# A change to a kernel

A Trainium2 kernel in Tile. Each change is traced through the code before it is run; then its result is given, and at the end why.

## The inputs

From the reference program:

~~~python
D_MODEL = 1024
BATCH = 1
SEQ = 256
DEPTH = 2
GRID_W = 64
CTX_LEN = 256
RET_HEADS = 4
RET_HD = 128
RET_W = RET_HEADS * RET_HD
RET_CHUNK = 128
RET_GN_EPS = 1e-5
NA_HEADS = 8
NA_HD = 64
NA_W = NA_HEADS * NA_HD
NA_KR_MAX = 8
NA_KC = 16
MIX_W = RET_W + NA_W
IN_W = 4 * RET_W + 3 * NA_W
RWKV_HD = 64
RWKV_HEADS = D_MODEL // RWKV_HD
DECAY_LORA = 64
AAA_LORA = 64
GATE_LORA = 160
RWKV_GN_EPS = 64e-5
FFN_HIDDEN = 2816
N_EXPERTS = 8
TOP_K = 2
EXPERT_HIDDEN = 3584
N_EVEN = (DEPTH + 1) // 2
N_ODD = DEPTH // 2
ROPE_BASE = 10000.0
NORM_EPS = 1e-6
F32 = jnp.float32
kernel_name = 'hybrid_retention_natten_rwkv7_moe_dit'
~~~

The reference program's inputs, by name, type and shape:

~~~text
x: float32 [1, 256, 1024]
c: float32 [1, 1024]
ctx: float32 [1, 256, 1024]
c_ctx: float32 [1024]
ada_w: float32 [2, 1024, 6144]
ada_b: float32 [2, 6144]
norm_mix_w: float32 [2, 1024]
norm_ffn_w: float32 [2, 1024]
ev_w_in: float32 [1, 1024, 3584]
ev_ret_decay_f: float32 [1, 4]
ev_ret_decay_b: float32 [1, 4]
ev_ret_gn_w: float32 [1, 512]
ev_na_qn_w: float32 [1, 64]
ev_na_kn_w: float32 [1, 64]
ev_na_rpb: float32 [1, 8, 15, 31]
ev_w_out: float32 [1, 1024, 1024]
ev_ffn_w13: float32 [1, 1024, 5632]
ev_ffn_w2: float32 [1, 2816, 1024]
od_mu: float32 [1, 6, 1024]
od_w_rkv: float32 [1, 3, 1024, 1024]
od_w0: float32 [1, 2, 1024]
od_w1: float32 [1, 2, 1024, 64]
od_w2: float32 [1, 2, 64, 1024]
od_a0: float32 [1, 2, 1024]
od_a1: float32 [1, 2, 1024, 64]
od_a2: float32 [1, 2, 64, 1024]
od_g1: float32 [1, 1024, 160]
od_g2: float32 [1, 160, 1024]
od_k_k: float32 [1, 1024]
od_k_a: float32 [1, 1024]
od_r_k: float32 [1, 1024]
od_ln_w: float32 [1, 1024]
od_ln_b: float32 [1, 1024]
od_w_o: float32 [1, 1024, 1024]
od_router: float32 [1, 1024, 8]
od_moe_w13: float32 [1, 8, 1024, 7168]
od_moe_w2: float32 [1, 8, 3584, 1024]
~~~

## The kernel

This version passes the check below. Parts that the changes do not touch are left out, as marked.

~~~python
from contextlib import ExitStack
import concourse.bass as bass
import concourse.tile as tile
from concourse import mybir
from concourse._compat import with_exitstack
F32 = mybir.dt.float32
F32R = mybir.dt.float32r
BF16 = mybir.dt.bfloat16
I32 = mybir.dt.int32
AF = mybir.ActivationFunctionType
ALU = mybir.AluOpType
AX = mybir.AxisListType
PSUM = bass.MemoryType.PSUM
D = 1024
KC = 8
ADA_PE = (4, 5, 6)
NTOK = 512
LAT = 256
FFC = 22
NE = 8
EH = 3584
# ... lines 22 to 28 stand in the diff
VOFF, NV = {}, 0
for _n, _w in _VCOLS:
    VOFF[_n] = NV
    NV += _w
_CCOLS = [("ident", 128), ("blkones", 128), ("iota", 128), ("tri", 128), ("mask", 256), ("reset", 512),
          ("tokcol", 8)]
COFF, NC_A = {}, 0
for _n, _w in _CCOLS:
# ... lines 37 to 43 left out
class Plan:
    def __init__(self, bufs):
        self.bufs, self.units, self.count = bufs, [], {}
        self.written, self.readers, self.users = {}, {}, {}
    def new(self, tag):
        n = self.count[tag] = self.count.get(tag, -1) + 1
        return tag, n
    def add(self, eng, cost, fn, r=(), w=(), mb=0, after=()):
# ... lines 52 to 74 left out
        after = [[] for _ in range(n)]
# ... lines 76 to 85 left out
        at, start, on = [0.0] * n, [0.0] * n, [None] * n
# ... lines 87 to 99 left out
        for _ in range(n):
# ... lines 101 to 135 left out
def body(ctx: ExitStack, tc: tile.TileContext, A, out, dbg=None):
    nc = tc.nc
    V, S, G, T = nc.vector, nc.scalar, nc.gpsimd, nc.tensor
    cp = ctx.enter_context(tc.tile_pool(name="cp", bufs=1))
    wps = ExitStack()
    wq = {}
    def open_weights(raw, w, **kw):
        wq["raw"], wq["w"] = raw, w
        wq["p"] = wps.enter_context(tc.tile_pool(name="wp", bufs=4, side="right", **kw))
    open_weights(3, 3)
    ps = ctx.enter_context(tc.tile_pool(name="ps", bufs=8, space=PSUM))
    def bank(name="bank"):
        return ps.tile([128, 512], F32, tag="bank", name=name)
# ... lines 149 to 153 left out
    sT = sp.tile([128, 2, D], F32, name="sT")
    nc.sync.dma_start(sT.rearrange("p a b -> p (a b)"),
                      bass.AP(tensor=A["cb"].tensor, offset=A["cb"].offset, ap=[[0, 128], [1, 2 * D]]))
    scol = sp.tile([128, KC, 2], F32, name="scol")
    nc.scalar.dma_start(scol, A["cbc"])
    vec = cp.tile([128, NV], F32, name="vec")
    nc.scalar.dma_start(vec, A["vec"])
    S.activation(sT, sT, AF.Silu)
    S.activation(scol, scol, AF.Silu)
    cst = cp.tile([128, NC_A], F32, name="cst")
# ... lines 164 to 166 left out
    def ccol(name, a=0, b=None):
        o = COFF[name]
        w = dict(_CCOLS)[name]
        return cst[:, o + a:o + (w if b is None else b)]
    ident = ccol("ident")
    blkones = ccol("blkones")
    ones = cp.tile([128, 128], F32, name="ones")
    V.memset(ones, 1.0)
    mhalf = cp.tile([128, 1], F32, name="mhalf")
    V.memset(mhalf, -0.5)
    eps6 = cp.tile([128, 4], F32, name="eps6")
    V.memset(eps6[:, 0:1], 1e-6)
    V.memset(eps6[:, 1:2], 1e-5)
    V.memset(eps6[:, 2:3], 64e-5)
# ... lines 181 to 194 stand in the diff
    def split(src, shape, tag, eng=None, bufs=None, pool=None, n=None):
        pool = pool or wq["p"]
        hi = pool.tile(shape, F32R, tag=tag + "h", name=tag + "h", bufs=bufs)
        lo = pool.tile(shape, F32R, tag=tag + "l", name=tag + "l", bufs=bufs)
        if n is not None:
            hi, lo = hi[:, :n], lo[:, :n]
        S.copy(hi, src)
        (eng or V).tensor_sub(lo, src, hi.bitcast(F32))
        return hi, lo
    def mm3(dst, ah, al, bh, bl, start, stop):
        T.matmul(dst, ah, bh, start=start, stop=False)
        T.matmul(dst, ah, bl, start=False, stop=False)
        T.matmul(dst, al, bh, start=False, stop=stop)
    late = []
    fill = {"ada": [], "n": -4}
    def run_late():
        if late:
            late.pop(0)()
# ... lines 213 to 215 left out
    def ws_split(raw, j, kn=KC, eng=None):
        return split(raw[:, j * kn * 128:(j + 1) * kn * 128].rearrange("p (k m) -> p k m", k=kn), [128, kn, 128], "w",
                     bufs=wq["w"], eng=eng)
    def ws_linear(blocks, rhs, n, evac, per_block=2, kn=KC, eng=None, between=None, pre=()):
# ... lines 220 to 246 left out
    mcol = {}
    for l in range(2):
        for s in range(2):
            mcol[l, s] = cp.tile([128, 48], F32, name=f"mcol{l}{s}")
    acol = {}
    def ada_block(l, b, ctx_too):
        raw = load_raw(A["ada"][l, b])
# ... lines 254 to 262 left out
    def ada_block_pe(i):
        raw = load_raw(A["adac"][i]).rearrange("p (k m) -> p k m", k=KC)
# ... lines 265 to 270 left out
        def add():
            for s in range(2):
                for j in range(2):
                    S.activation(mcol[0, s][:, c + j:c + j + 1], b[:, 2 * j + s:2 * j + s + 1], AF.Identity,
                                 bias=vcol("ada_b0", c + j))
        return add
    def rsqrt_small(a):
        G.tensor_tensor(a, a, mhalf.to_broadcast([128, a.shape[1]]), op=ALU.pow)
# ... lines 279 to 296 left out
    def norm_mod(pool, l, which, n, hf=None, ssq=None, lo_eng=None, each=None):
# ... lines 298 to 300 left out
        sh = [mcol[l, s][:, 3 * which * 8:(3 * which + 1) * 8] for s in range(ns)]
# ... lines 302 to 304 left out
        for k in range(KC):
# ... lines 306 to 309 left out
            if hf is None:
                f = pool.tile([128, NTOK], F32, tag="tmp", name="nf", bufs=5)
                dst = [f[:, s * LAT:(s + 1) * LAT] for s in range(ns)]
            else:
                dst = hf(k)
            for s in range(ns):
                S.activation(dst[s], t[:, s * LAT:(s + 1) * LAT], AF.Identity,
                             bias=sh[s][:, k:k + 1])
# ... lines 318 to 335 left out
    hp = l0.enter_context(tc.tile_pool(name="hp", bufs=1))
    with tc.tile_pool(name="st", bufs=1) as wq["rp"]:
# ... lines 338 to 350 left out
        raw = load_raw(A["w_rq"][0])
        pre = [ws_split(raw, j, eng=G) for j in range(2)]
        wq["rp"] = rp0
        hh, hl = norm_mod(hp, 0, 0, NTOK, ssq=ssq, lo_eng=lambda k: G if k % 2 else V)
    del wq["rp"]
    wq["raw"] = 3
    at = ExitStack()
# ... lines 358 to 374 left out
    def ev_rqk(which):
        def f(m, b):
            sc = 1.0 if which == 0 else 128.0 ** -0.5
# ... lines 378 to 412 left out
        two = []
        return f
    def tm_linear(name, dst, between=None):
        banks = [bank("tm") for _ in range(4)]
        for kh in range(2):
# ... lines 418 to 453 left out
        S.activation(e1, dc[0], AF.Exp, scale=lg[:, h:h + 1])
        S.activation(e2, dc[1], AF.Exp, scale=lg[:, 4 + h:5 + h])
# ... lines 456 to 463 left out
    def retention(h):
# ... lines 465 to 474 left out
        for seg in range(2):
            o = seg * LAT
            sc = bank("sc")
# ... lines 478 to 489 left out
        yb, cb2 = bank("yb"), bank("cr")
# ... lines 491 to 522 left out
        S.activation(f, yt, AF.Copy, scale=vcol("gnw", h))
# ... lines 524 to 548 left out
    def attention(hp2, hh2, seg):
# ... lines 550 to 558 left out
        if seg == 0:
            bias = w2t("bias").rearrange("p (a b) -> p a b", a=2)
# ... lines 561 to 593 left out
    def residual(l, gate, n, ssq=None):
# ... lines 595 to 609 left out
    ws_linear(wblocks("w_outa", 0, 2), lambda k: mix[k], NTOK, residual(0, 2, NTOK), per_block=4, kn=4,
              between=att_tick)
# ... lines 612 to 618 left out
    hh, hl = norm_mod(hp, 0, 1, NTOK, ssq=ssq)
# ... lines 620 to 622 left out
    for gi, gk in enumerate((8, 8, 6)):
        hid = []
# ... lines 625 to 645 left out
    pp = pa.enter_context(tc.tile_pool(name="pp", bufs=1, side="right", reuse_waits="tile"))
    open_weights(3, 4, reuse_waits="tile")
    NP, NG = 2, 4
# ... lines 649 to 680 left out
    def mixed(s, k, n, tag, bufs, pool, eng=None):
# ... lines 682 to 689 left out
    def k_outer(ap, s, nm, n):
        raw = load_raw(ap, nm * 1024)
        ws = [split(raw[:, j * 1024:(j + 1) * 1024].rearrange("p (k m) -> p k m", k=KC), [128, KC, 128], "w",
# ... lines 693 to 710 left out
        S.activation(kr, b, AF.Copy, scale=vcol("k_k", m))
# ... lines 712 to 724 left out
        raw = load_raw(A["wk"][b])
# ... lines 726 to 731 left out
        V.scalar_tensor_tensor(x2, x2, 0.5, hv[k], op0=ALU.mult, op1=ALU.subtract)
# ... lines 733 to 738 left out
    late.extend([ev_later(m, kb[m]) for m in range(4)])
# ... lines 740 to 749 left out
    rts = [xs[1][:, p] for p in range(KC)]
# ... lines 751 to 762 left out
    open_weights(2, 2, reuse_waits="tile")
    rw = ExitStack()
    rw.enter_context(tc.manual_schedule())
    gp_ = rw.enter_context(tc.tile_pool(name="gp", bufs=1, reuse_waits="tile"))
    bs, pr = ExitStack(), ExitStack()
    rp = pr.enter_context(tc.tile_pool(name="rp", bufs=1, reuse_waits="tile"))
    pools = {}
    SPLIT = ("wh", "wl", "ogh", "ogl", "wah", "wal", "wbh", "wbl", "hth", "htl")
    M = gp_.tile([128, 2, 8, NP, CH], F32, name="M")
# ... lines 772 to 775 left out
    og = xs[1]
    MAP = dict(lo=("rp", [128, 2, NTOK], 1), lo2=("rp", [128, 2, 128], 2), sa=("rp", [128, 2, NTOK], 2), Y=("rp", [128, 2, NTOK], 2), Lc=("rp", [128, NTOK], 2),
# ... lines 778 to 783 left out
               UV=("bp", [128, 2, 4, 2, 128], 2), Sd=("bp", [128, NP * 64], 3), rec=("bp", [128, 2, W_LAT + 128], 3), X=("bp", [128, NP * 128], 2),
# ... lines 785 to 790 left out
               hth=("ro", [128, 2, D], 1), htl=("ro", [128, 2, D], 1), rw=("gp", [128, 5, 2, NE], 1),
               rs=("gp", [128, 4, 2], 1), sel=("ro", [128, 2, NE], 1), gate=("ro", [128, 2, NE], 1),
               rank=("ro", [128, 2, NE], 1), cnt=("ro", [128, NE + 1], 1),
# ... lines 794 to 798 left out
    slots = {}
    VG = {"DVE": V, "POOL": G}
    either = lambda c: {"DVE": c, "POOL": 2 * c}
    SAME = {"hth": "Yo0", "htl": "ro0"}
    def t(b):
        pool, shape, n = MAP[b[0]]
        k = b[0], b[1] % n
        if k not in slots:
            pl = {"rp": rp, "gp": gp_, "wp": wq["p"], "ps": ps}.get(pool) or pools[pool]
            slots[k] = pl.tile(shape, F32R if b[0] in SPLIT else F32, tag="bank" if pool == "ps" else SAME.get(b[0], f"{b[0]}{k[1]}"),
                               name=f"{b[0]}{k[1]}", **({} if pool == "ps" else {"bufs": 1}))
        return slots[k]
    def values(g):
        raw = new("raw")
        u("SP", .1, lambda: nc.sync.dma_start(t(raw), A["wv"][g]), w=[raw], mb=1)
        wh, wl = [new("wh"), new("wh")], [new("wl"), new("wl")]
        for i in range(2):
            src = lambda i=i: t(raw)[:, i * 1024:(i + 1) * 1024].rearrange("p (k m) -> p k m", k=4)
# ... lines 817 to 839 left out
    def decays(i, d):
# ... lines 841 to 849 left out
        for j in range(2):
# ... lines 851 to 853 left out
            u("ACT", .6, lambda j=j, b=b: S.activation(t(sa)[:, j], t(b), AF.Tanh, scale=.5,
                                                       bias=hb[:, j * 16 + z * 8 + p:j * 16 + z * 8 + p + 1]), w=[b, (*sa, j)])
# ... lines 856 to 861 left out
        u("DVE", .62, lambda: V.tensor_tensor_scan(t(Lc), ccol("reset"), t(sa)[:, 0], 0.0, op0=ALU.mult, op1=ALU.add),
          r=[sg], w=[Lc])
        for j, x in enumerate((X0, al)):
            u("ACT", .6, lambda j=j, x=x: S.activation(t(X0) if j == 0 else t(sa)[:, 1], t(sa)[:, 1], AF.Identity,
                                                       scale=bka[:, j, p:p + 1], bias=bka[:, 2 + j, p:p + 1]),
# ... lines 867 to 895 left out
        u(either(.35), 0, lambda e: VG[e].tensor_mul(Rv(XR), rts[p], t(PR)), r=[PR, ("rts", p)], w=[(*XR, "R")])
# ... lines 897 to 905 left out
            u("DVE", .4, lambda: V.scalar_tensor_tensor(t(bon), t(bon), vcol("r_k", p), rts[p], op0=ALU.mult,
                                                        op1=ALU.mult), r=[("rts", p)], w=[(*bon, 0), (*bon, 1)])
    def products(i, d):
# ... lines 909 to 919 left out
        dst = lambda: t(Lt)[:, :, pl] if z == 0 else t(Ld)[:, 1, :, pl]
        di = (*Lt, pl) if z == 0 else (*Ld, 1, pl)
        dis = [(*di, q) for q in range(3)]
        for h in range(2):
            b = new("bp3")
            bv = lambda b=b: t(b).rearrange("p (c a t) -> p c a t", c=4, a=2)
# ... lines 926 to 933 left out
            u("DVE", .35, lambda h=h, bv=bv: V.tensor_mul(XAv(XR)[HR[1 - h], 0:4, h], bv()[HR[1 - h], :, 0],
                                                         mk(0, HR[1 - h], 4)), w=[b, (*XR, 1 - h, h, 0)])
            u("DVE", .35, lambda h=h, bv=bv: V.tensor_mul(t(SK)[:, :, h], bv()[:, :, 1], mk(1, slice(0, 128), 4)),
              w=[b, (*SK, h)])
# ... lines 938 to 950 left out
                u("DVE", .35, lambda h=h, v=v: V.tensor_mul(XAv(XR)[HR[1 - h], 4:8, h], v()[HR[1 - h]],
                                                           mk(0, HR[1 - h], 4)), w=[b, (*XR, 1 - h, h, 1)])
# ... lines 953 to 992 left out
    def solve(g):
# ... lines 994 to 1012 left out
            u({"DVE": c, "POOL": 2 * c}, 0, lambda e, n=n, s=s, tv=tv: VG[e].tensor_mul(
                tv(), t(un)[:, s + 1:, s:s + 1].to_broadcast([128, n, s + 1]),
                t(um)[:, s:s + 1, :s + 1].to_broadcast([128, n, s + 1])), r=[un, um], w=[ut])
            u({"DVE": c, "POOL": 2 * c}, 0, lambda e, s=s, tv=tv: VG[e].tensor_add(t(um)[:, s + 1:, :s + 1], t(um)[:, s + 1:, :s + 1], tv()), r=[ut],
              w=[um])
# ... lines 1018 to 1027 left out
        for z in range(2):
            b = new("bg")
            def first(z=z, b=b):
# ... lines 1031 to 1041 left out
            b2 = new("bg")
            def second(z=z, b2=b2):
                for c in range(8):
                    for pl in range(NP):
                        o = (c * NP + pl) * 32
                        for h in range(2):
                            rhs = Mt[r2[h], 0, c, pl, 32:64] if z == 0 else M[r1[h], 1, c, pl, 0:32]
                            T.matmul(t(b2)[rb[z][h], o:o + 32], t(wt)[ra[z][h], o:o + 32], rhs, start=True, stop=True)
            u("PE", 1.05, second, r=[*ms, ("Mt", 0), ("Mt", 1), (*wt, z)], w=[b2])
            def back(z=z, b2=b2):
                for h in range(2):
                    dst = cl(Mt[r1[h], 0])[:, :, 32:64] if z == 0 else cl(M[r2[h], 1])[:, :, 0:32]
# ... lines 1054 to 1066 left out
    both = lambda a, h: a[HR[h]].rearrange("p (z a g i) -> p z a g i", z=2, a=NP, g=2)[:, :, :, h]
    z2 = lambda a: a.rearrange("p (z a) -> p z a", z=2)
    YO = ("Yo", 0)
    def recurrence(g):
# ... lines 1071 to 1073 left out
        def load_v(seg):
            UV = UVs[seg] = new("UV")
# ... lines 1076 to 1080 left out
        for n in range(8):
# ... lines 1082 to 1113 left out
            yb = new("by") if seg == 0 else None
            for z in range(2):
                oi, nx = ([(*UVs[1 - k // 4], "own", k, z, h) for h in range(2)] if k < 8 else None for k in (n, n + 1))
                src = [(*rec, z), *[(*UV, "V", z, h) for h in range(2)], *oi]
# ... lines 1118 to 1181 left out
            if seg == 0:
                for z in range(2):
                    def take_y(z=z, yb=yb, n=n, ci=ci):
                        q = HR[ci[z] % 2]
                        yv = t(YO)[q, ci[z] // 2, gp].rearrange("p a h i -> p h a i")
                        src = t(yb)[q, :256].rearrange("p (h a i) -> p h a i", h=2, a=NP)
# ... lines 1188 to 1198 left out
    def readout(g):
# ... lines 1200 to 1213 left out
        def gate():
# ... lines 1215 to 1228 left out
        ys = lambda k: t(YO)[:, k, gp].rearrange("p a h i -> p (a h) i")
        mk = lambda j, k: t(mu)[:, j, k].rearrange("p a h -> p (a h)")
        for k in range(2):
            u("DVE", .35, lambda k=k: V.tensor_reduce(mk(0, k), ys(k), axis=AX.X, op=ALU.add),
              r=[("Yc", g, 2 * k), ("Yc", g, 2 * k + 1)], w=[(*mu, 0)])
        u("DVE", .08, lambda: V.tensor_scalar(fl(t(mu)[:, 0]), fl(t(mu)[:, 0]), 1.0 / 64, None, op0=ALU.mult), w=[(*mu, 0)])
        for k in range(2):
            u("DVE", .35, lambda k=k: V.tensor_sub(
                t4(yn)[:, k].rearrange("p a h i -> p (a h) i"), ys(k),
                mk(0, k).rearrange("p (a b) -> p a b", b=1).to_broadcast([128, n8, 64])), r=[(*mu, 0)], w=[yn])
        u("ACT", .52, lambda: S.activation(y3(t4(y2)), y3(t4(yn)), AF.Square), r=[yn], w=[y2])
        u("DVE", .62, lambda: V.tensor_reduce(fl(t(mu)[:, 1]), y3(t4(y2)), axis=AX.X, op=ALU.add), r=[y2], w=[(*mu, 1)])
        u("DVE", .08, lambda: V.tensor_scalar(fl(t(mu)[:, 2]), fl(t(mu)[:, 1]), 1.0 / 64, 64e-5, op0=ALU.mult, op1=ALU.add),
          r=[(*mu, 1)], w=[(*mu, 2)])
        u("POOL", 1.6, lambda: rsqrt_small(fl(t(mu)[:, 2])), w=[(*mu, 2)])
        u("DVE", .62, lambda: V.tensor_mul(
            yw(t4(yn)), yw(t4(yn)), t(lnt)[:, 0].rearrange("p b h i -> p (b h i)").rearrange(
                "p (a w) -> p a w", a=1).to_broadcast([128, 2, W])), r=[lnt, y2], w=[yn])
        u("DVE", .62, lambda: V.tensor_mul(y3(t4(yn)), y3(t4(yn)), col(t(mu)[:, 2])), r=[(*mu, 2)], w=[yn])
        for k in range(2):
            def add(k=k):
                yv = t4(yn)[:, k].rearrange("p a h i -> p h a i")
                V.tensor_add(yv, yv, t(vt)[:, k])
            u("DVE", .35, add, r=[(*vt, k)], w=[yn])
        tb = new("by")
        def turn():
            for pl in range(NP):
                for k in range(2):
                    o = pl * LAT + k * 128
                    T.transpose(t(tb)[:, o:o + 128], t4(yn)[:, k, pl].rearrange("p h i -> p (h i)"), ident)
        u("PE", .8, turn, r=[yn], w=[tb])
        u("DVE", .62, lambda: V.tensor_mul(og[:, gp].rearrange("p a t -> p (a t)"), t(tb), tg(gs)), r=[gs],
          w=[tb, *[("rts", p) for p in range(g * NP, g * NP + NP)]])
    ts = ExitStack()
    ogi = {}
    x0 = xs[0]
    al = q1.tile([128, 8], F32, name="acol_moe")
    mod_cols(1, 0, 1, al)
    sh = mcol[1, 0][:, 24:32]
    rt = q1.tile([128, KC, NE], F32, name="rt")
# ... lines 1269 to 1275 stand in the diff
        h, l = ogi[p] = new("ogh"), new("ogl")
        u("ACT", .3, lambda: S.copy(t(h), og[:, p]), r=[TP, ("rts", p)], w=[h])
        u(either(.35), 0, lambda e: VG[e].tensor_sub(t(l), og[:, p], t(h).bitcast(F32)), r=[("rts", p), h], w=[l])
    def cut_rest():
        pr.close()
        pools["tp"] = ts.enter_context(tc.tile_pool(name="tp", bufs=1, reuse_waits="tile"))
    def tail():
        wb, wbl, LD = new("wbh"), new("wbl"), new("Ld")
        def split_to(hi, lo, src, h, l, c, r):
            u("ACT", c * .85, lambda: S.copy(hi(), src()), r=r, w=[h])
            u(either(c), 0, lambda e: VG[e].tensor_sub(lo(), src(), hi().bitcast(F32)), r=[*r, h], w=[l])
        def residual_add(m, b):
            u("DVE", .35, lambda: V.scalar_tensor_tensor(x0[:, m], t(b)[:, :LAT], mcol[1, 0][:, 16 + m:17 + m], x0[:, m],
                                                         op0=ALU.mult, op1=ALU.add), w=[b, ("x", m)])
        rwt, rs = new("rw"), new("rs")
        b0 = new("bg")
        def shift():
            for k in range(KC):
                T.matmul(t(b0)[:, :NE], sh[:, k:k + 1].to_broadcast([128, 128]), rt[:, k], start=(k == 0), stop=(k == KC - 1))
        u("PE", 1.8, shift, r=[TP], w=[b0])
        u("ACT", .1, lambda: S.copy(shl, t(b0)[:, :NE]), w=[b0, ("shl",)])
        for j in range(4):
            for i in range(2):
# ... lines 1299 to 1301 left out
                u("SP", .1, lambda j=j, i=i, tw=tw: nc.sync.dma_start(tw().rearrange("p k c -> p (k c)"),
# ... lines 1303 to 1314 left out
        yb = [new("bxu"), new("bxu"), new("bsn"), new("bsn")]
        lg, ssa, UN = new("by"), new("ssa"), new("un")
        tu = lambda a: t(a) if a[0] == "ssa" else t(UN).rearrange("p a b -> p (a b)")[:, a[2] * LAT:(a[2] + 1) * LAT]
        for m in range(KC):
            b = new("bp3")
            def rest(m=m, b=b):
                for k in range(2):
                    mm3(t(b)[:, :LAT], t(wb)[:, m, k], t(wbl)[:, m, k], t(ogi[6 + k][0]), t(ogi[6 + k][1]), k == 0, k == 1)
# ... lines 1323 to 1325 left out
            u("ACT", .3, lambda m=m, yx=yx: S.activation(tu(yx), x0[:, m], AF.Copy, scale=al[:, m:m + 1]), r=[("x", m)],
              w=[yx])
            u("ACT", .3, lambda m=m, sq=sq: S.activation(tu(sq), x0[:, m], AF.Square), r=[("x", m)], w=[sq])
            if m:
                u(either(.35), 0, lambda e, sq=sq: VG[e].tensor_add(t(ssa), t(ssa), tu(sq)), r=[sq], w=[ssa])
            def turn(m=m, yx=yx):
                for k in range(2):
                    T.transpose(t(yb[2 * k + m // 4])[:, m % 4 * 128:m % 4 * 128 + 128], tu(yx)[:, k * 128:k * 128 + 128],
                                ident)
            def logits(m=m, yx=yx):
                for k in range(2):
                    T.matmul(t(lg)[:, k * NE:k * NE + NE], tu(yx)[:, k * 128:k * 128 + 128], rt[:, m],
                             start=m == k == 0, stop=m == KC - 1 and k == 1)
# ... lines 1339 to 1353 stand in the diff
                T.matmul(t(sb)[:, k:k + 1], t(ssa)[:, k * 128:k * 128 + 128], ones[:, 0:1], start=True, stop=True)
        u("PE", .43, sums, r=[ssa], w=[sb])
        rv = lambda i: t(rs)[:, i]
        u("DVE", .08, lambda: V.tensor_scalar(rv(0), t(sb)[:, 0:2], 1.0 / D, 1e-6, op0=ALU.mult, op1=ALU.add), w=[sb, (*rs, 0)])
        u("POOL", .8, lambda: rsqrt_small(rv(0)), w=[(*rs, 0)])
        hth, htl = new("hth"), new("htl")
        sel, gate, rank, cnt = (new(n) for n in ("sel", "gate", "rank", "cnt"))
        for k in range(2):
            for half in range(2):
                b, c = yb[2 * k + half], slice(half * 512, half * 512 + 512)
                u("ACT", .5, lambda k=k, b=b, c=c: S.activation(t(hth)[:, k, c], t(b), AF.Copy, scale=t(rs)[:, 0, k:k + 1]),
                  r=[(*rs, 0)], w=[b, (*hth, k, half)])
                u("DVE", .65, lambda k=k, b=b, c=c: V.scalar_tensor_tensor(
                    t(htl)[:, k, c], t(b), t(rs)[:, 0, k:k + 1], t(hth)[:, k, c].bitcast(F32), op0=ALU.mult,
                    op1=ALU.subtract), r=[(*rs, 0), (*hth, k, half)] + ([sel] if k else []), w=[b, (*htl, k, half)])
        rw_ = lambda i: t(rwt)[:, i]
        more, same = (*UN, 0), new("ut")
        mv = lambda i: tu(more).rearrange("p (k e i f) -> p k e i f", k=2, e=NE, i=2)[:, :, :, i]
        sv = lambda: t(same)[:, :128].rearrange("p (k e f) -> p k e f", k=2, e=NE)
        def pairs(i):
            a = rw_(0).rearrange("p k (e f) -> p k e f", f=1) if i else rw_(0).rearrange("p k (f e) -> p k f e", f=1)
            return a.to_broadcast([128, 2, NE, NE])
        lows = low.rearrange("p (k e) f -> p k e f", k=1).to_broadcast([128, 2, NE, NE])
        for k in range(2):
            u("DVE", .09, lambda k=k: V.scalar_tensor_tensor(
                rw_(0)[:, k], t(lg)[:, k * NE:k * NE + NE], t(rs)[:, 0, k:k + 1], shl, op0=ALU.mult, op1=ALU.add),
              r=[("shl",), (*rs, 0)], w=[lg, (*rwt, 0)])
        u("DVE", .2, lambda: V.tensor_tensor(sv(), pairs(0), pairs(1), op=ALU.is_equal), r=[(*rwt, 0)], w=[same])
        u("DVE", .2, lambda: V.tensor_tensor(mv(0), pairs(0), pairs(1), op=ALU.is_gt), r=[(*rwt, 0)], w=[(*more, 0)])
        u("DVE", .2, lambda: V.tensor_mul(mv(1), sv(), lows), r=[same], w=[(*more, 1)])
        u("DVE", .35, lambda: V.tensor_reduce(rw_(1).rearrange("p k e -> p (k e)"), tu(more).rearrange(
            "p (a b) -> p a b", b=2 * NE), axis=AX.X, op=ALU.add), r=[(*more, 0), (*more, 1)], w=[(*rwt, 1)])
        rb, ib = new("bg"), new("wt")
        before = lambda i: t(ib).bitcast(BF16)[:, i * 128:i * 128 + 128]
        selb = lambda i: t(ib).bitcast(BF16)[:, 256 + i * NE:256 + i * NE + NE]
        u("POOL", .3, lambda: G.tensor_copy(before(0), ccol("tri")), r=[TP], w=[(*ib, 0)])
        u("POOL", .3, lambda: G.tensor_copy(before(1), ones), r=[TP], w=[(*ib, 1)])
        def ranks():
            for k in range(3):
                for v in range(min(k + 1, 2)):
                    T.matmul(t(rb)[:, k * NE:k * NE + NE], before(v != k), selb(v), start=(v == 0),
                             stop=(v == min(k, 1)))
        chosen = lambda dst: V.tensor_scalar(dst, rw_(1).rearrange("p k e -> p (k e)"), 1.5, None, op0=ALU.is_lt)
        u("DVE", .08, lambda: chosen(t(ib).bitcast(BF16)[:, 256:256 + 2 * NE]), r=[(*rwt, 1)], w=[(*ib, 2)])
        u("DVE", .08, lambda: chosen(t(sel).rearrange("p k e -> p (k e)")), r=[(*rwt, 1)], w=[sel])
        u("PE", .5, ranks, r=[(*ib, i) for i in range(3)], w=[rb])
# ... lines 1400 to 1406 stand in the diff
            u(eng, .09, fn, r=r, w=[*R, *w])
        small(lambda: V.tensor_reduce(rv(1), rw_(0), axis=AX.X, op=ALU.max), r=[(*rwt, 0)])
        small(lambda: V.tensor_sub(rw_(2), rw_(0), b3(rv(1))), r=[(*rwt, 0)])
        small(lambda: S.activation(rw_(3), rw_(2), AF.Exp), "ACT")
        small(lambda: V.tensor_mul(rw_(4), rw_(3), t(sel)), r=[sel])
        small(lambda: V.tensor_reduce(rv(2), rw_(4), axis=AX.X, op=ALU.add))
# ... lines 1413 to 1430 stand in the diff
        pools["ro"] = wps.enter_context(tc.tile_pool(name="ro", bufs=1, side="right", reuse_waits="tile"))
        pools["bp"] = bs.enter_context(tc.tile_pool(name="bp", bufs=1, side="right", reuse_waits="tile"))
        for b in ("lnt", "vt"):
            t((b, 0))
        for i in range(3):
            for h in range(2):
                G.memset(t(("rec", i))[HR[1 - h], :, O_R + h * 128:O_R + h * 128 + 128], 0.0)
# ... lines 1438 to 1441 left out
    ds = [{} for _ in pieces]
# ... lines 1443 to 1451 left out
        solve(g)
        recurrence(g)
        readout(g)
    pieces_done = [("dr", g, z, pl, k) for g in range(NG) for z in range(2) for pl in range(NP) for k in range(4)]
    u(None, 0, cut_rest, r=pieces_done + [("coef", p) for p in range(KC)] + [("dv", g, q) for g in range(NG) for q in range(4)],
      w=[TP])
    for p in range(KC):
# ... lines 1459 to 1611 stand in the diff
    wps.close()
def _consts():
    import numpy as np
    f = np.float32
    p = np.arange(128)
    ca = np.zeros((128, NC_A), f)
    def put(name, a):
        ca[:, COFF[name]:COFF[name] + a.shape[1]] = a
    put("ident", np.eye(128, dtype=f))
    put("blkones", ((p[:, None] // 64) == (p[None] // 64)).astype(f))
    put("iota", np.broadcast_to(np.arange(128, dtype=f), (128, 128)))
# ... lines 1623 to 1629 left out
    def putb(name, a):
        cb[:, BOFF[name]:BOFF[name] + a.shape[1]] = a
    perm = np.zeros((128, 128), f)
    for i in range(128):
        base, r = i // 64 * 64, i % 64
        if r < 32:
            perm[base + r + 32, i] = -1.0
# ... lines 1637 to 1653 left out
def prep(inp):
# ... lines 1655 to 1666 left out
    two = lambda v: np.concatenate([v, v])[:, None]
    bc = lambda v: np.broadcast_to(v, (128, 4))
    o["lower"] = C(np.broadcast_to((np.arange(NE)[None] < np.arange(NE)[:, None]).astype(f).reshape(NE * NE), (128, NE * NE)))
    parts = [col(g["ada_b"][0]), col(g["ada_b"][1]), col(g["norm_mix_w"][0]), col(g["norm_mix_w"][1]),
# ... lines 1671 to 1675 left out
    def ws(w, pb=2):
# ... lines 1677 to 1699 left out
    bias = g["ev_na_rpb"][0][:, np.clip(ro, 0, 14), np.clip(co, 0, 30)]
    bias = np.where(ok[None], bias, f(-1e30)).astype(f, copy=False)
# ... lines 1702 to 1714 left out
    m13 = g["od_moe_w13"][0].reshape(NE, 2, 4, 128, 2, 14, 256)
# ... lines 1716 to 1718 left out
def kernel(**inputs):
# ... lines 1720 to 1724 left out
    A = {n: nc.dram_tensor("in_" + n, a.shape, mybir.dt.from_np(a.dtype), kind="ExternalInput").ap()
# ... lines 1726 to 1730 left out
    got = np.asarray(r.results[0]["out_0"])
    return np.ascontiguousarray(got.transpose(2, 1, 0).reshape(1, LAT, D))
~~~

## The check

Each version is built for the chip and then run in the instruction-level simulator with its race detector on. The run must end, and the outputs must be finite and agree with the reference within bounds. A version can fail by a data race, a semaphore race, a deadlock, NaN or inf, wrong values, a read of memory that it has not written, or a refusal by the build. The simulator fills memory that was never written with NaN and refuses most reads of bytes that still belong to an earlier tile. Tile gives a tile its slot at its first write; tiles of one tag take their slots in the order in which the code first writes them, while other ready work may be reordered; a deadlock over slots is found when the kernel is built.

## Change 1, to the kernel above

~~~diff
--- before.py
+++ after.py
@@ -22,7 +22,7 @@
 CH = 64
 DECAY_C = 0.6065306597126334
 LN2 = 0.6931471805599453
-RAWS, RAWS2 = 8, 1
+RAWS, RAWS2, RAWS3 = 8, 6, 1
 _VCOLS = [("ada_b0", 48), ("ada_b1", 48), ("nmw0", 8), ("nmw1", 8), ("nfw0", 8), ("nfw1", 8),
           ("gnw", 4), ("qnw", 1), ("knw", 1), ("mu", 48), ("w0", 16), ("a0", 16), ("k_k", 8), ("k_a", 8),
           ("r_k", 8), ("decf", 4), ("decb", 4)]
@@ -181,14 +181,6 @@
     V.memset(eps6[:, 3:4], 8.0 * LN2)
     xs = [cp.tile([128, KC, LAT], F32, name="xl"), cp.tile([128, KC, LAT], F32, name="xc")]
     def load_raw(ap, n=2048):
-        if wq.get("early"):
-            return wq["early"].pop(0)
-        if RAWS2 and "n" in wq:
-            wq["n"] = (wq["n"] + 1) % (RAWS + RAWS2)
-            if wq["n"] >= RAWS:
-                raw = wq["p"].tile([128, 2048], F32, tag="raw2", name="raw2", bufs=RAWS2)
-                nc.sync.dma_start(raw[:, :n], ap)
-                return raw
         raw = wq.get("rp", wq["p"]).tile([128, 2048], F32, tag="raw", name="raw", bufs=wq["raw"])
         nc.sync.dma_start(raw[:, :n], ap)
         return raw
@@ -1269,7 +1261,7 @@
     nc.scalar.dma_start(rt, A["router"])
     low = q1.tile([128, NE, NE], F32, name="low")
     nc.scalar.dma_start(low.rearrange("p e f -> p (e f)"), A["lower"])
-    cnti = cp.tile([128, 1], I32, name="cnti")
+    cnti = cp.tile([128, NE + 1], I32, name="cnti")
     shl = q1.tile([128, NE], F32, name="shl")
     TP = ("tp",)
     def og_parts(p):
@@ -1339,15 +1331,6 @@
             u("PE", .25, turn, r=[yx], w=[yb[m // 4], yb[2 + m // 4]])
             u("PE", .43, logits, r=[yx], w=[lg])
         u(None, 0, open_expert_weights, after=[k for k, v in MAP.items() if v[0] == "tp"], w=[("wp",)])
-        for i in range(2 * 2):
-            def part(i=i):
-                return early[i // 2][:, i % 2 * 1024:i % 2 * 1024 + 1024].rearrange("p (k m) -> p k m", k=2)
-            def high(i=i, part=part):
-                cut.append([wq["p"].tile([128, 2, 512], F32R, tag="w" + n, name="w" + n, bufs=wq["w"]) for n in "hl"])
-                S.copy(cut[i][0], part())
-            u("ACT", .95, high, r=[("early", i // 2), ("wp",)], w=[("cuth", i), ("cut",)])
-            u("DVE", 1.1, lambda i=i, part=part: V.tensor_sub(cut[i][1], part(), cut[i][0].bitcast(F32)), r=[("cuth", i)],
-              w=[("cutl", i)])
         sb = new("bg")
         def sums():
             for k in range(2):
@@ -1400,7 +1383,7 @@
         u("DVE", .09, lambda: V.tensor_copy(t(rank).rearrange("p t e -> p (t e)"), t(rb)[:, :2 * NE]), w=[rb, rank])
         u("DVE", .09, lambda: V.tensor_copy(t(cnt)[:, :NE], t(rb)[:, 2 * NE:3 * NE]), w=[rb, cnt])
         u("DVE", .09, lambda: V.tensor_reduce(t(cnt)[:, NE:], t(cnt)[:, :NE], axis=AX.X, op=ALU.max), w=[cnt])
-        u("DVE", .09, lambda: V.tensor_copy(cnti, t(cnt)[:, NE:]), w=[cnt])
+        u("DVE", .09, lambda: V.tensor_copy(cnti, t(cnt)), w=[cnt])
         b3 = lambda a: a.rearrange("p (a b) -> p a b", b=1).to_broadcast([128, 2, NE])
         R = [(*rs, 1)]
         def small(fn, eng="DVE", r=(), w=()):
@@ -1413,18 +1396,29 @@
         small(lambda: V.reciprocal(rv(3), rv(2)))
         small(lambda: V.tensor_mul(t(gate), rw_(4), b3(rv(3))), w=[gate])
         got.extend(t_ for t_ in (hth, htl, sel, gate, rank))
-    got, early, cut = [], {}, []
+    got = []
     MQ = ("mq",)
-    first = []
-    for j in range(4):
-        first += [A["m13"][0, j, kh] for kh in range(2)] + ([A["m2"][0, j - 1]] if j else [])
+    PAIRS = 7
+    order = []
+    for n in range(NE * PAIRS + 1):
+        if n < NE * PAIRS:
+            e, j = n // PAIRS, n % PAIRS * 2
+            order += [A["m13"][e, j + c, kh] for kh in range(2) for c in range(2)]
+        if n:
+            e, j = (n - 1) // PAIRS, (n - 1) % PAIRS * 2
+            order += [A["m2"][e, j + c] for c in range(2)]
+    ring, RING = [], RAWS + 1 + RAWS2 + RAWS3
+    def ring_load(i):
+        nc.sync.dma_start(ring[i % RING], order[i % len(order)])
     def to_experts():
         bs.close()
-        wq["rp"] = wps.enter_context(tc.tile_pool(name="wr", bufs=1, side="right", reuse_waits="tile"))
-        wq["raw"], wq["n"] = RAWS, -1
+        pool = wps.enter_context(tc.tile_pool(name="wr", bufs=1, side="right", reuse_waits="tile"))
+        ring.extend(pool.tile([128, 2048], F32, name=f"ring{i}") for i in range(RAWS))
     def open_expert_weights():
         ts.close()
-        wq["p"], wq["w"] = wps.enter_context(tc.tile_pool(name="wp", bufs=4, side="right", reuse_waits="tile")), 6
+        ring.append(og.rearrange("p k t -> p (k t)"))
+        pool = wps.enter_context(tc.tile_pool(name="ws", bufs=1, side="right", reuse_waits="tile"))
+        ring.extend(pool.tile([128, 2048], F32, name=f"ring{RAWS + 1 + i}") for i in range(RAWS2))
     def switch():
         wps.close()
         pa.close()
@@ -1459,153 +1453,194 @@
         og_parts(p)
     u(None, 0, to_experts, w=[MQ],
       after=[k for k, v in MAP.items() if v[0] == "bp"])
-    def early_load(i):
-        early[i] = load_raw(first[i])
-    def last_early():
-        early[RAWS] = og.rearrange("p k t -> p (k t)")
-        nc.sync.dma_start(early[RAWS], first[RAWS])
-    load_early = lambda a, b, r: [u("SP", .1, lambda i=i: early_load(i), r=r, w=[("early", i)], mb=1) for i in range(a, b)]
-    load_early(0, 8, [MQ])
+    load_early = lambda a, b, r, w=(): [u("SP", .1, lambda i=i: ring_load(i), r=r, w=[("early", i), *w], mb=1) for i in range(a, b)]
+    load_early(0, RAWS, [MQ])
     tail()
-    u("SP", .1, last_early, r=[("early", RAWS - 1)], w=[("early", RAWS), *[("rts", p) for p in range(KC)]], mb=1)
+    load_early(RAWS, RAWS + 1, [("wp",)], [("rts", p) for p in range(KC)])
+    load_early(RAWS + 1, RAWS + 1 + RAWS2, [("wp",)])
     pl_.run()
     rw.close()
     l1.close()
-    wq["early"] = [early[i] for i in range(RAWS + 1)]
     me = ExitStack()
+    me.enter_context(tc.manual_schedule())
     mp = me.enter_context(tc.tile_pool(name="mp", bufs=1))
     hth, htl, sel, gate, rank = (t(x) for x in got)
+    done = RAWS + 1 + RAWS2
+    assert RING == done + RAWS3
+    ring.extend(mp.tile([128, 2048], F32, name=f"ring{done + i}") for i in range(RAWS3))
+    for i in range(RAWS3):
+        ring_load(done + i)
+    NP_ = NE * PAIRS
+    HALF = [slice(0, 64), slice(64, 128)]
+    gu = [[bank("gu0"), bank("gu1")], [bank("gv")]]
+    hT = [bank("hT0"), bank("hT1")]
+    ye = [bank("ye0"), bank("ye1")]
+    misc = bank("misc")
+    xg0 = [mp.tile([128, KC, 4, 64], F32, name=f"xg0{i}") for i in range(2)]
+    xg1 = [mp.tile([128, KC, 64], F32, name=f"xg1{i}") for i in range(2)]
+    oh0 = mp.tile([128, 2, 4, 64], F32R, name="oh0")
+    ohd = [mp.tile([128, 2, 2, 64], F32R, name=f"ohd{i}") for i in range(2)]
+    ohT = [[mp.tile([128, LAT], F32R, name=f"ohT{b}{i}") for i in range(2)] for b in range(2)]
+    gsl = [[mp.tile([128, 1], F32, name=f"gsl{b}{i}") for i in range(2)] for b in range(2)]
+    es = [[mp.tile([128, 256], F32, name=f"es{b}{i}") for i in range(2)] for b in range(2)]
+    hid = [[mp.tile([128, 2, 128], F32, name=f"hid{b}{i}") for i in range(2)] for b in range(2)]
+    ysp = [[mp.tile([128, 512], F32R, name=f"ys{b}{k}") for k in range(2)] for b in range(2)]
+    more = [None] * NE
     def experts(blk):
+        first = 128 * blk
         if blk:
-            V.tensor_scalar(rank, rank, float(-128 * blk), None, op0=ALU.add)
-        prepped, ybs, gus, hid = {}, {}, {}, {}
-        def gather(e, first=False):
-            oh = mp.tile([128, 2, 2, 128], F32R, tag="oh", name="oh", bufs=1)
+            V.tensor_scalar(rank, rank, float(-first), None, op0=ALU.add)
+        def slots(dst, t, e, b):
+            V.tensor_scalar(dst, ccol("iota", b * 64, b * 64 + 64).rearrange("p (a s) -> p a s", a=1).to_broadcast(
+                [128, dst.shape[1], 64]), rank[:, t, e:e + 1], sel[:, t, e:e + 1], op0=ALU.is_equal, op1=ALU.mult)
+        def rows_of(dst, oh, n, q):
+            for k in range(2):
+                m = 2 * q + k
+                for i in range(2):
+                    for t in range(2):
+                        T.matmul(dst[:, k * n:(k + 1) * n], (hth, htl)[i][:, t, m * 128:(m + 1) * 128], oh(t),
+                                 start=(i == t == 0), stop=(i == t == 1))
+        def gather0(half):
+            x = xg0[half]
+            for e in range(4):
+                for t in range(2):
+                    slots(oh0[:, t, e:e + 1], t, 4 * half + e, 0)
+            for q in range(4):
+                b = (misc, hT[1])[q % 2] if not half else misc
+                rows_of(b, lambda t: oh0[:, t].rearrange("p e s -> p (e s)"), 256, q)
+                for k in range(2):
+                    m, src = 2 * q + k, b[:, k * 256:(k + 1) * 256]
+                    dst = x[:, m].rearrange("p e s -> p (e s)")
+                    if k:
+                        S.activation(dst, src, AF.Identity, bias=sh[:, m:m + 1])
+                    else:
+                        V.tensor_scalar(dst, src, sh[:, m:m + 1], None, op0=ALU.add)
+                yield
+        def gather1(e):
+            oh = ohd[1]
             for t in range(2):
-                for x in range(2):
-                    V.tensor_scalar(oh[:, t, x], ccol("iota"), rank[:, t, e + x:e + x + 1], sel[:, t, e + x:e + x + 1],
-                                    op0=ALU.is_equal, op1=ALU.mult)
-            if first:
-                for i in range(len(cut), 6):
-                    src = early[i // 2][:, i % 2 * 1024:i % 2 * 1024 + 1024].rearrange("p (k m) -> p k m", k=2)
-                    h, l = (wq["p"].tile([128, 2, 512], F32R, tag="w" + n, name="w" + n, bufs=wq["w"]) for n in "hl")
-                    S.copy(h, src)
-                    tc.keep_in_program_order(V.tensor_sub(l, src, h.bitcast(F32)))
-                    cut.append((h, l))
-            xg = [[mp.tile([128, KC, 128], F32R, tag="xg", name="xg", bufs=6) for _ in range(2)] for _ in range(2)]
-            banks = {}
-            order = [(i, q) for q in range(4) for i in range(2)]
-            for i, q in order:
-                if not i:
-                    banks[q] = bank("xg")
-                for k in range(2):
-                    for t in range(2):
-                        T.matmul(banks[q][:, k * 256:k * 256 + 256],
-                                 (hth, htl)[i][:, t, (2 * q + k) * 128:(2 * q + k + 1) * 128],
-                                 oh[:, t].rearrange("p x s -> p (x s)"), start=(i == k == t == 0), stop=(i == k == t == 1))
-                if i:
-                    v = banks[q].rearrange("p (k x s) -> p k x s", k=2, x=2)
-                    kx = [(2 * q + k, k, x) for k in range(2) for x in range(2)]
-                    for m, k, x in kx:
-                        S.activation(xg[x][0][:, m], v[:, k, x], AF.Identity, bias=sh[:, m:m + 1])
-                    for m, k, x in kx:
-                        V.scalar_tensor_tensor(xg[x][1][:, m], v[:, k, x], sh[:, m:m + 1], xg[x][0][:, m].bitcast(F32),
-                                               op0=ALU.add, op1=ALU.subtract)
-                    yield
-            b, b2 = bank("ohT"), bank("gsl")
+                slots(oh[:, t], t, e, 1)
+            for q in range(4):
+                rows_of(misc[:, q * 128:(q + 1) * 128], lambda t: oh[:, t, 0], 64, q)
+            V.tensor_tensor(xg1[e % 2], misc.rearrange("p (k s) -> p k s", k=KC),
+                            sh.rearrange("p (k s) -> p k s", s=1).to_broadcast([128, KC, 64]), op=ALU.add)
+        def prepare(e, b):
+            oh = ohd[b]
             ohf = oh.bitcast(F32)
-            for x in range(2):
+            if not b:
                 for t in range(2):
-                    T.transpose(b[:, x * LAT + t * 128:x * LAT + t * 128 + 128], ohf[:, t, x], ident)
-                for t in range(2):
-                    T.matmul(b2[:, x:x + 1], ohf[:, t, x], gate[:, t, e + x:e + x + 1], start=(t == 0), stop=(t == 1))
-            ohT = mp.tile([128, 2, LAT], F32R, tag="ohT", name="ohT", bufs=2)
-            S.copy(ohT.rearrange("p x t -> p (x t)"), b)
-            gsl = mp.tile([128, 2], F32, tag="gsl", name="gsl", bufs=2)
-            S.copy(gsl, b2[:, :2])
-            for x in range(2):
-                prepped[e + x] = (*xg[x], ohT[:, x], gsl[:, x:x + 1])
-        def up(e, j, between=None):
-            xh, xl = prepped[e][:2]
-            b = bank("gu")
-            for kh in range(2):
-                raw = load_raw(A["m13"][e, j, kh])
-                for kq in range(2):
-                    h, l = cut.pop(0) if cut else split(raw[:, kq * 1024:(kq + 1) * 1024].rearrange(
-                        "p (k m) -> p k m", k=2), [128, 2, 512], "w", bufs=wq["w"])
-                    for k2 in range(2):
-                        k = kh * 4 + kq * 2 + k2
-                        mm3(b, xh[:, k], xl[:, k], h[:, k2], l[:, k2], k == 0, k == KC - 1)
-                if between and not kh:
-                    between()
-            s = mp.tile([128, 256], F32, tag="es", name="es", bufs=3)
-            S.activation(s, b[:, :256], AF.Silu)
-            V.tensor_mul(s, s, b[:, 256:])
-            gus[e, j] = s
-        def turn(e, j):
-            s = gus.pop((e, j))
-            b = bank("hT")
+                    slots(oh[:, t], t, e, 0)
+            v = lambda t: ohf[:, t].rearrange("p c s -> p (c s)")
+            for t in range(2):
+                T.transpose(misc[:, t * 128:(t + 1) * 128], v(t), ident)
+            for t in range(2):
+                T.matmul(misc[:, 256:257], v(t), gate[:, t, e:e + 1], start=(t == 0), stop=(t == 1))
+            S.copy(ohT[b][e % 2], misc[:, :LAT])
+            V.tensor_copy(gsl[b][e % 2], misc[:, 256:257])
+        def slot_of(n):
+            return (0 if n == 0 else 4 + 6 * (n - 1)), 8 + 6 * n if n < NP_ - 1 else 4 + 6 * n
+        def raw(i):
+            return ring[(base + i) % RING]
+        def up(n, b):
+            e = n // PAIRS
+            g = gu[b][n % len(gu[b])]
+            w = slot_of(n)[0]
+            x = xg0[e // 4][:, :, e % 4] if b == 0 else xg1[e % 2]
+            for k in range(KC):
+                for c in range(2):
+                    T.matmul(g[HALF[c]], x[:, k], raw(w + k // 4 * 2 + c)[:, k % 4 * 512:k % 4 * 512 + 512], start=(k == 0),
+                             stop=(k == KC - 1))
+            s = es[b][n % 2]
+            S.activation(s, g[:, :256], AF.Silu)
+            V.tensor_mul(s, s, g[:, 256:])
+        def turn(n, b):
+            s, h = es[b][n % 2], hid[b][n % 2]
             for i in range(2):
-                T.transpose(b[:, i * 128:(i + 1) * 128], s[:, i * 128:(i + 1) * 128], ident)
-            hidh = mp.tile([128, 2, 128], F32R, tag="hidh", name="hidh", bufs=3)
-            hidl = mp.tile([128, 2, 128], F32R, tag="hidl", name="hidl", bufs=3)
-            bv = b[:, :256].rearrange("p (a b) -> p a b", a=2)
-            S.copy(hidh, bv)
-            V.tensor_sub(hidl, bv, hidh.bitcast(F32))
-            hid[e, j] = hidh, hidl
-        def down(e, j):
-            hidh, hidl = hid.pop((e, j))
-            if j == 0:
-                ybs[e] = [bank("ye"), bank("ye")]
-            yb = ybs[e]
-            raw, hl = load_raw(A["m2"][e, j]), []
+                T.transpose(hT[b][:, i * 128:(i + 1) * 128], s[:, i * 128:(i + 1) * 128], ident)
+            S.copy(h.rearrange("p a s -> p (a s)"), hT[b][:, :256])
+        def down(n, b):
+            e, j = n // PAIRS, n % PAIRS
+            h, y = hid[b][n % 2], ye[b]
+            w = slot_of(n)[1]
+            for c in range(2):
+                for i in range(2):
+                    for o in range(2):
+                        T.matmul(y[HALF[o]], h[:, i, c * 64:c * 64 + 64],
+                                 raw(w + c)[:, i * 1024 + o * 512:i * 1024 + o * 512 + 512], start=(j == c == i == 0),
+                                 stop=(j == PAIRS - 1 and c == i == 1))
+            if j == PAIRS - 1:
+                g = gsl[b][e % 2]
+                S.activation(ysp[b][0], y, AF.Copy, scale=g)
+                V.scalar_tensor_tensor(ysp[b][1], y, g, ysp[b][0].bitcast(F32), op0=ALU.mult, op1=ALU.subtract)
+        def scatter(e, b, q, last=False):
+            dst = ((misc, hT[1]), (gu[0][0], gu[0][1]), (gu[1][0], hT[0]))[q % 3 if last else 0]
+            for k in range(2):
+                for i in range(2):
+                    T.matmul(dst[i][:, :LAT], ysp[b][k][HALF[i], q * 128:(q + 1) * 128], ohT[b][e % 2][HALF[i]],
+                             start=(k == 0), stop=(k == 1))
             for i in range(2):
-                h, l = split(raw[:, i * 1024:(i + 1) * 1024].rearrange("p (k m) -> p k m", k=2),
-                             [128, 2, 512], "w", bufs=wq["w"])
-                hl.append((h, l))
-            for i, n in ([(i, n) for i in range(2) for n in range(2)] if (e, j) != (NE - 1, 13) else
-                         [(i, n) for n in range(2) for i in range(2)]):
-                mm3(yb[n], hidh[:, i], hidl[:, i], hl[i][0][:, n], hl[i][1][:, n], j == 0 and i == 0, j == 13 and i == 1)
-            if j == 13:
-                yh, yl = (mp.tile([128, D], F32R, tag=n, name=n, bufs=1) for n in ("yh", "yl"))
-                g = prepped[e][3]
-                for n in range(2):
-                    c = slice(n * 512, n * 512 + 512)
-                    S.activation(yh[:, c], yb[n], AF.Copy, scale=g)
-                    V.scalar_tensor_tensor(yl[:, c], yb[n], g, yh[:, c].bitcast(F32), op0=ALU.mult, op1=ALU.subtract)
-                ybs[e] = yh, yl
-        def scatter(e):
-            ys, ohT = ybs.pop(e), prepped[e][2]
+                m = q + 4 * i
+                V.scalar_tensor_tensor(x0[:, m], dst[i][:, :LAT], mcol[1, 0][:, 40 + m:41 + m], x0[:, m],
+                                       op0=ALU.mult, op1=ALU.add)
+        base = blk * len(order)
+        if blk:
+            for i in range(RING):
+                ring_load(base + i)
+        loaded = RING
+        def second(e):
+            return tc.If(more[e] > first + 64)
+        for _ in gather0(0):
+            pass
+        parts = iter(())
+        up(0, 0)
+        for e in range(NE):
+            more[e] = nc.values_load(cnti[0:1, e:e + 1], min_val=0, max_val=256)
+        with second(0):
+            gather1(0)
+            up(0, 1)
+        for n in range(NP_):
+            e, j = n // PAIRS, n % PAIRS
+            if n + 1 < NP_:
+                up(n + 1, 0)
+            turn(n, 0)
+            if j == 2:
+                prepare(e, 0)
+            down(n, 0)
+            with second(e):
+                if j < PAIRS - 1:
+                    up(n + 1, 1)
+                turn(n, 1)
+                if j == 2:
+                    prepare(e, 1)
+                down(n, 1)
+            if j == PAIRS - 1 and n + 1 < NP_:
+                with second(e + 1):
+                    up(n + 1, 1)
+            for _ in range(6):
+                if loaded < len(order):
+                    ring_load(base + loaded)
+                    loaded += 1
+            if e:
+                if j < 4:
+                    scatter(e - 1, 0, j)
+                if j == 4:
+                    with second(e - 1):
+                        for q in range(4):
+                            scatter(e - 1, 1, q)
+            if n == 2 * PAIRS:
+                parts = gather0(1)
+            next(parts, None)
+            if j == PAIRS - 2 and e + 1 < NE:
+                with second(e + 1):
+                    gather1(e + 1)
+        with second(NE - 1):
             for q in range(4):
-                b = bank("sc")
-                for i in range(2):
-                    m = 2 * q + i
-                    for k in range(2):
-                        T.matmul(b[:, i * LAT:(i + 1) * LAT], ys[k][:, m * 128:(m + 1) * 128], ohT, start=(k == 0),
-                                 stop=(k == 1))
-                for m in (2 * q, 2 * q + 1):
-                    V.scalar_tensor_tensor(x0[:, m], b[:, m % 2 * LAT:m % 2 * LAT + LAT], mcol[1, 0][:, 40 + m:41 + m],
-                                           x0[:, m], op0=ALU.mult, op1=ALU.add)
-                if e == NE - 1:
-                    nc.sync.dma_start(out[:, 2 * q:2 * q + 2], x0[:, 2 * q:2 * q + 2])
-                yield
-        steps = [(e, j) for e in range(NE) for j in range(14)]
-        parts = iter(list(gather(0, blk == 0)))
-        up(0, 0)
-        for n, (e, j) in enumerate(steps):
-            if n + 1 < len(steps):
-                up(*steps[n + 1], between=lambda: turn(e, j))
-            else:
-                turn(e, j)
-            down(e, j)
-            if j == 5 and e % 2 and e + 1 < NE:
-                parts = gather(e + 1)
-            if j == 1 and e:
-                parts = scatter(e - 1)
-            next(parts, None)
-        list(scatter(NE - 1))
+                scatter(NE - 1, 1, q)
+        for q in range(4):
+            scatter(NE - 1, 0, q, True)
+            nc.sync.dma_start(out[:, q:q + 5:4], x0[:, q:q + 5:4])
     experts(0)
-    cv = nc.values_load(cnti[0:1, 0:1], min_val=0, max_val=256)
+    cv = nc.values_load(cnti[0:1, NE:NE + 1], min_val=0, max_val=256)
     with tc.If(cv > 128):
         experts(1)
     me.close()
~~~

### Trace

1. The hunks, in order.
- Constants: `RAWS, RAWS2, RAWS3 = 8, 6, 1`.
- `load_raw` loses its `early` and `raw2` branches.
- `cnti` grows to [128, 9].
- The four `high`/`tensor_sub` unit pairs in `tail` are removed.
- `cnti` now receives all of `cnt`.
- New `order` list and a `ring` of 16 tiles [128, 2048] F32: 8 in `wr`, then `og`, then 6 in `ws`.
- Early loads 0..14 go through `ring_load`; `ring15` sits in `mp`. Eight fixed PSUM tiles of tag `bank`, `manual_schedule`, 64-slot halves, and `tc.If` on `more[e]`.

2. `cnti`. `cnt` is [128, NE+1]; columns 0..7 are copied from `rb`, column 8 is the max, both before the copy. `more[e]` reads column e and `cv` reads column 8. All nine columns are written.

3. Removed units. They read `early` and `("wp",)` and produced `cut`, which the new `experts` never names. `wq["rp"]`, `wq["raw"]` and `wq["w"]` are no longer set for the experts, and no printed line after that point calls `load_raw` or `split`.

4. Does `ring` fill in index order? `to_experts` extends 0..7, `open_expert_weights` appends 8..14, `mp` gives 15. The second runs after the `tp` users, which read `ogi`, split from `og` as written by the last `readout`; the first runs after the `bp` users. The full MAP is left out. Load 8 reads `("wp",)`, so `ring[8]` exists, and writes every `("rts", p)`, which places it after the `og_parts` readers of `og`.

5. Does `slot_of` match `order`? n=0 gives items 0..3; n=1 gives m13 4..7 and m2 8, 9; n=2 gives 10..13 and 14, 15. The length is 4+55·6+2 = 336. `up(n)` starts at 4+6(n−1): up(55) at 328. `down(n)` starts at 8+6n: down(54) at 332; down(55) uses 4+330 = 334, the final two items. Within a group the order is kh outer, c inner, which is `w + k // 4 * 2 + c`; column `k % 4 * 512` equals the old `kq*1024 + k2*512`.

6. Does a load overwrite a live item? Trip 0 reads items 4..9, including `up(1, 1)` in `second(0)`, then loads 16..21 over items 0..5. After trip n, items up to 9+6n are consumed and the loads overwrite up to item 5+6n. Trip n+1 needs 10+6n..15+6n, loaded by trip n−1 or earlier. At j=6 the extra `up(n + 1, 1)` stands before the loads. Trip 53 loads 334 and 335 over items 318 and 319, long consumed. For blk 1, base 336 is 0 mod 16, so the slots repeat.

7. PSUM count. gu0, gu1, gv, hT0, hT1, ye0, ye1 and misc make 8 against `bufs=8`. First writes come in the order misc, hT1, gu0, gv, gu1, hT0, ye0, ye1. Each needs only a slot from the tail's bank tiles, whose last accesses lie inside `pl_.run()`. No ninth tile is asked for, so no slot cycle forms.

8. Written-bits. The Trainium skill, "PSUM — Partial Sum Buffer", states that a starting matmul clears the bits of its bank only on the quadrants it writes, and leaves data in place. `up` interleaves two groups on `g[HALF[0]]` and `g[HALF[1]]`: quadrants 0-1 against 2-3, so they are independent. `down` starts both o at `j == c == i == 0`, again on separate halves, and nothing else writes `ye[b]`. In `rows_of` group k=0 finishes its four matmuls before k=1 starts. In `prepare` the start on `misc[:, 256:257]` keeps the transposed columns 0..255, which `S.copy` then reads.

9. Row tiles. The same page warns that different row tiles must not write one bank together. `scatter` uses `HALF[i]` rows with `dst[i]`: misc and hT1, gu0 and gu1, gv and hT0, always two banks. The next TensorE write to either bank follows the VectorE read of it, which Tile orders.

10. Operand legality. The matmuls that write 64 partitions take F32 operands (`xg0`, `xg1`, `hid`, ring). The float32r matmuls (`rows_of`, `scatter`) write all 128 partitions. Both `scatter` operands start at the same partition, 0 or 64. On float32r with K=64 at row 64 the Trainium skill does not say. The `tensor_tensor` in `gather1` has one PSUM input, `misc`, all 512 columns written by q=0..3.

11. Values. `s` holds (c, slot) on partitions and 256 hidden columns. The transpose gives `h[:, i, c*64:...]`, paired with m2 chunk j+c at `i*1024 + o*512`. `y` holds (o, slot) by 512 features. `ohd` repeats the one-hot over c, so `ohT` and `gsl` are valid on both halves. `ysp[HALF[i], q*128:]` is feature block 4i+q, which is `m`. `out[:, q:q+5:4]` stores blocks q and q+4; q=0..3 cover all eight, each after its last addition. Empty slots have zero `ohT` rows and add nothing.

12. Buffer lifetimes. `ysp[b]` is written at j=6, read at j=0..3 (b=0) or j=4 (b=1) of the next expert, and rewritten at j=6. `ohT`, `gsl` and `xg1` alternate on e%2: `prepare(e)` at j=2 writes e%2 while the scatter reads (e−1)%2. `ohd[1]` is written by `gather1(e+1)` at j=5 and read by `prepare(e+1, 1)` at the next j=2. `gather0(1)` runs over n=14..17 and `xg0[1]` is first read by `up(28, 0)`. `up(n+1, 1)` writes `es[1][(n+1)%2]` while `turn(n, 1)` reads the other one.

13. Can a taken branch read what a skipped branch should have written? Every b=1 step for expert e (`gather1`, `up`, `turn`, `prepare`, `down`, `scatter`) sits under `second(e)`, one condition per expert: `gather1(e + 1)` and the j=6 `up` under `second(e + 1)`, the scatter under `second(e - 1)`. `gv` in the last scatter is written before it is read. With a count above 64 all steps run, otherwise none, and ranks 64..127 are then unused.

14. SBUF per partition. `ws` is 48 KiB against the old 48 + 8. `mp` is 8+16+4+2+2+4+4+4+8 = 52 KiB against 2+24+4+3+6+8 = 47. The first phase shrinks by 8 KiB and the second by 3.

15. Control flow. Each block holds about 80 `tc.If` units and eight loaded values, nested under `cv > 128` for blk 1. Ring DMAs cross these units, and gv and ye1 take their slots inside one. All semaphores here come from Tile; on limits for registers or nested blocks the Trainium skill does not say.

16. Weighing. The printed lines yield no certain fault: indices, ring distance, banks, bits and branch pairing all close. The riskiest new access is the ring overwrite of weights that the conditional half still reads, closed by `up(n + 1, 1)` standing before the `ring_load` loop and by the margin of four items in step 6. What remains possible is a build refusal over the conditional blocks or the float32r row tile, then a race across a branch. The forecast is a pass.

Verdict before the run: it passes the check (chance of passing: 60 in 100).

### Result

The version passed the check. It also gave the right result on a Trainium2 chip.

## Why change 1 passed

A near version failed with a data race:

~~~text
PsumBankConflict: PSUM bank conflict (core 0): PE WRITE(misc_11203) and the earlier PE WRITE(misc_11203) both use PSUM bank 0, partitions 0-31, and nothing orders them: the earlier instruction is PE instruction #6126 and engine PE is only synchronized with PE instructions through #6124. PSUM collision: two Tensor Engine matmuls from different row tiles (stationary operands at SBUF partitions 0 and 64, tiling mode 64x128) write the same PSUM bank quadrant (partitions 0-127 and 0-127) without ordering. The PE array runs different row tiles of one tiling mode concurrently; on trn2 this is NRT error 1004 (PSUM_COLLISION) at 4 or more fp32 columns per matmul and silently wrong sums at 1-2 columns [cut]
~~~

From that version to this one:

~~~diff
--- before.py
+++ after.py
@@ -1574,13 +1574,12 @@
                 V.scalar_tensor_tensor(ysp[b][1], y, g, ysp[b][0].bitcast(F32), op0=ALU.mult, op1=ALU.subtract)
         def scatter(e, b, q, last=False):
-            dst = (misc, hT[1], gu[0][0], gu[1][0])[q] if last else misc
-            for i in range(2):
-                m = q + 4 * i
-                for k in range(2):
-                    T.matmul(dst[:, i * LAT:(i + 1) * LAT], ysp[b][k][HALF[i], q * 128:(q + 1) * 128], ohT[b][e % 2][HALF[i]],
+            dst = ((misc, hT[1]), (gu[0][0], gu[0][1]), (gu[1][0], hT[0]))[q % 3 if last else 0]
+            for k in range(2):
+                for i in range(2):
+                    T.matmul(dst[i][:, :LAT], ysp[b][k][HALF[i], q * 128:(q + 1) * 128], ohT[b][e % 2][HALF[i]],
                              start=(k == 0), stop=(k == 1))
             for i in range(2):
                 m = q + 4 * i
-                V.scalar_tensor_tensor(x0[:, m], dst[:, i * LAT:(i + 1) * LAT], mcol[1, 0][:, 40 + m:41 + m], x0[:, m],
+                V.scalar_tensor_tensor(x0[:, m], dst[i][:, :LAT], mcol[1, 0][:, 40 + m:41 + m], x0[:, m],
                                        op0=ALU.mult, op1=ALU.add)
         base = blk * len(order)
~~~

The easiest place to break is `scatter`. Its stationary operand `ysp[b][k][HALF[i], q * 128:(q + 1) * 128]` starts at SBUF partition 0 for i=0 and at 64 for i=1, 64 rows each, so the two halves are different row tiles, and each writes all 128 PSUM partitions. The rule comes from the Trainium skill, "PSUM — Partial Sum Buffer", and from the message alike: different row tiles of one tiling mode may not write one bank and quadrant unless ordered, and program order on TensorE is not enough.

The near version wrote both halves into one tile, `dst[:, i * LAT:(i + 1) * LAT]`, with `dst` equal to `misc` outside the last scatter. Disjoint columns do not help. The message names two writes of `misc_11203`, stationary operands at partitions 0 and 64, tiling mode 64x128; these are likely the last i=0 matmul and the first i=1 matmul. By the message this gives error 1004 on trn2; no chip run of the near version is shown.

The passing version gives each half its own bank through `dst[i][:, :LAT]`: `(misc, hT[1])`, `(gu[0][0], gu[0][1])`, `(gu[1][0], hT[0])`. Across calls, i=0 always takes the first tile of a pair and i=1 the second, and the next write to either bank waits for the `V.scalar_tensor_tensor` that reads it.

The trace in hindsight. Step 9 decided it: "always two banks" for the two row tiles of `scatter`. The "about 80 `tc.If` units" of step 15 holds: 1 before the loop, 56 `second(e)`, 7 at j=6, 7 at j=4, 7 at j=5 and 1 after the loop make 79 per block. Steps 4 and 14 rested on left-out lines: part of `MAP`, and the other pools live beside `ws` and `mp`. The result settles the open doubts about the build: the build accepted the conditional blocks, the loaded values and the float32r matmul with 64 rows at partition 64. On the branches that this run took, the race detector reported nothing, and the chip run gave the right result.

To carry over. When a change slices matmul operands of one tiling mode to start at SBUF partitions 0 and 64, check that the two halves write different PSUM tiles or different quadrants, or that a wait or an explicit drain stands between them; different columns of one bank and quadrant are not enough.
